# A change to a kernel

A Trainium2 kernel in raw Bass. Each change is traced through the code before it is run; then its result is given, and at the end why.

## The inputs

From the reference program:

~~~python
D_MODEL = 2048
BATCH = 1
SEQ = 256
DEPTH = 1
HEAD_DIM = 64
N_FOX_HEADS = 16
N_DIL_HEADS = 16
FOX_WIDTH = N_FOX_HEADS * HEAD_DIM
DIL_WIDTH = N_DIL_HEADS * HEAD_DIM
MIX_WIDTH = FOX_WIDTH + DIL_WIDTH
ROPE_THETA = 500000.0
ROPE_DIM = HEAD_DIM // 4
DILATED_PAIRS = ((128, 1), (512, 4), (2048, 16))
Q_BLOCK = 128
PEER_HEADS = 8
PEER_N_KEYS = 128
PEER_N_EXPERTS = PEER_N_KEYS * PEER_N_KEYS
PEER_KEY_DIM = 256
PEER_HALF = PEER_KEY_DIM // 2
PEER_TOPK = 16
PEER_TOKEN_BLOCK = 128
RMS_EPS = 1e-6
IN_COLS = 3 * FOX_WIDTH + N_FOX_HEADS + 3 * DIL_WIDTH
MIX_WIDTH_2 = D_MODEL
SWA_WIDTH = 3 * MIX_WIDTH_2 // 8
SWA_HEADS = SWA_WIDTH // HEAD_DIM
SWA_KV_HEADS = SWA_HEADS // 3
SWA_GROUP = SWA_HEADS // SWA_KV_HEADS
WINDOW = 128
SWA_BLOCK = 128
REL_BUCKETS = 32
REL_MAX_DIST = 128
GLA_WIDTH = 3 * MIX_WIDTH_2 // 8
GLA_HEADS = 4
GLA_DV = GLA_WIDTH // GLA_HEADS
GLA_DK = GLA_DV // 2
GLA_LOWRANK = 16
GLA_CHUNK = 64
GATE_NORMALIZER = 16.0
GATE_LOG_MIN = -1.0
def setup_inputs(seed=0):
    out = dict(first_inputs(seed))
    for name, value in second_inputs(seed + 1).items():
        if name != "x":
            out[name + "_2"] = value
    return out
def setup_inputs(seed=0):
    import zlib
    import numpy as np
    out = dict(_drawn_inputs(seed))
    spreads = {}
    factors = {'fox_out_gain': 4.153,
     'dil_out_gain': 3.711,
     'ffn_norm_gain': 22.267,
     'swa_sinks_2': 8.0,
     'gla_gate_b_2': 3.729,
     'gla_norm_2': 10.525,
     'sb_out_norm_2': 8.475,
     'swa_out_norm_2': 4.149,
     'norm_mlp_2': 2.997}
    for name, (base, spread) in spreads.items():
        noise = np.random.default_rng([zlib.crc32(name.encode()), seed]).standard_normal(out[name].shape)
        drawn = base * np.exp(spread * noise) if base else spread * noise
        out[name] = __import__('jax').numpy.asarray(drawn.astype(out[name].dtype))
    for name, factor in factors.items():
        out[name] = (out[name] * factor).astype(out[name].dtype)
    return out
~~~

## The kernel

This version passes the check below. Parts that the changes do not touch are left out, as marked.

~~~python
from contextlib import ExitStack
import numpy as np
import concourse.bass as bass
from concourse import mybir
ALU = mybir.AluOpType
ACT = mybir.ActivationFunctionType
F32 = mybir.dt.float32
F32R = mybir.dt.float32r
BF16 = mybir.dt.bfloat16
U32 = mybir.dt.uint32
AX = mybir.AxisListType.X
# ... lines 12 to 17 stand in the diff
EPS = 1e-6
NEG = -1e30
SUB = 8
RING = 4
WIDE = 512
IN1 = 6160
FQ, FK, FV, FG, DQ, DK, DV = 0, 1024, 2048, 3072, 3088, 4112, 5136
FOX_H = DIL_H = 16
IN2 = 5136
BQ, BK, BV, BL, AQ, AK, AV, BR, CQ, CK, CV = 0, 384, 768, 1536, 1552, 2320, 2576, 2832, 3600, 4112, 4624
SWA_H, SWA_G = 12, 3
GLA_H, GLA_K, GLA_V, GLA_R = 4, 96, 192, 16
# ... lines 30 to 32 left out
N1, NB1 = 440, 14
N2, NB2 = 428, 12
PEER_ROUNDS, MLP_ROUNDS = 8, 4
C_IDENT, C_IOTA = 0, 128
# ... lines 37 to 39 left out
TW = 383
# ... lines 41 to 83 left out
def build(nc, a, out):
    ctx = ExitStack()
    with ctx:
        def sb(name, shape, dt=F32, stack=ctx):
            return stack.enter_context(nc.sbuf_tensor(name, shape, dt))
        def sem(name):
            return ctx.enter_context(nc.semaphore(name))
# ... lines 91 to 97 left out
        stats = sb("stats", [P, 4, 16])
        big = sb("big", [P, 18464])
        proj1 = big[:, 0:NT * IN1].rearrange("p (t n) -> p t n", t=NT)
        proj2 = big[:, 0:NT * IN2].rearrange("p (t n) -> p t n", t=NT)
        mix = big[:, 12320:16416].rearrange("p (t n) -> p t n", t=NT)
        gain = big[:, 16416:18464]
# ... lines 104 to 112 left out
        last_gain = big[:, 0:D]
# ... lines 114 to 131 left out
        hid = big[:, 17184:18208].rearrange("p (t n) -> p t n", t=NT)
        with ExitStack() as part:
            x_hi = sb("x_hi", [P, KT, S], F32R, part)
            x_lo = sb("x_lo", [P, KT, S], F32R, part)
# ... lines 136 to 141 stand in the diff
            one2 = sb("one2", [P, 4, 3, 8, HALF_J], BF16, part)
# ... lines 143 to 164 left out
            buck = sb("buck", [33, TW + 1], F32, part)
            rel = sb("rel", [33, SWA_H], F32, part)
            relrow = sb("relrow", [SWA_H, TW + 1], F32, part)
# ... lines 168 to 181 left out
        ps = ctx.enter_context(nc.psum_tensor("ps", [P, 8, 512], F32))
# ... lines 183 to 185 left out
        ident = fix[:, C_IDENT:C_IDENT + P]
        iota = fix[:, C_IOTA:C_IOTA + P]
        def KC(at, n=P):
            return kc[:, at:at + n]
        raw_loaded = [sem(f"raw_loaded{i}") for i in range(RING)]
        hi_made, lo_made, chunk_used = sem("hi_made"), sem("lo_made"), sem("chunk_used")
        copied_out, added_out = sem("copied_out"), sem("added_out")
# ... lines 193 to 195 left out
        fix_loaded, kc_loaded, x_loaded = sem("fix_loaded"), sem("kc_loaded"), sem("x_loaded")
        gain_loaded, small_loaded, stats_set = sem("gain_loaded"), sem("small_loaded"), sem("stats_set")
        rows_stored, bias_loaded = sem("rows_stored"), sem("bias_loaded")
        squared, var_made, rooted, normed = sem("squared"), sem("var_made"), sem("rooted"), sem("normed")
        x_turned, x_hi_made, x_lo_made = sem("x_turned"), sem("x_hi_made"), sem("x_lo_made")
# ... lines 201 to 207 left out
        masks_made, rel_ready, rel_made, row_copied = sem("masks_made"), sem("rel_ready"), sem("rel_made"), sem("row_copied")
# ... lines 209 to 213 left out
        gla_abs, gla_soft, gla_log = sem("gla_abs"), sem("gla_soft"), sem("gla_log")
        gla_sum, gla_exp, gla_ops = sem("gla_sum"), sem("gla_exp"), sem("gla_ops")
        gla_dec, gla_decexp = sem("gla_dec"), sem("gla_decexp")
        gt_made, gt_copied, gs_made, gs_masked = sem("gt_made"), sem("gt_copied"), sem("gs_made"), sem("gs_masked")
        gd_made, state_made, go_made, go_copied = sem("gd_made"), sem("state_made"), sem("go_made"), sem("go_copied")
# ... lines 219 to 225 stand in the diff
        for name, nb, kind in (("in1", NB1, "act"), ("out1", 4, "add"), ("query", 4, "act"),
                               ("peer", 8 * PEER_ROUNDS, "both"),
# ... lines 228 to 233 left out
        def after(name):
            b, x, y, nb = sections[name]
            kind = {"in1": (1, 0), "query": (1, 0), "in2": (1, 0), "out1": (0, 1), "out2": (0, 1)}.get(name, (.5, .5))
            return b + nb, x + int(nb * kind[0]), y + int(nb * kind[1])
        def bank(parity, t):
            return 2 * parity + t
        def over_blocks(eng, nb, block, first=2, last=0):
            first = 4 if nb == 4 else first
# ... lines 242 to 256 left out
        def static(v):
            return isinstance(v, int)
        whole = [(0, D)]
        mix1_segs = [(0, 1024), (1024, 1024)]
# ... lines 261 to 266 stand in the diff
            def load(B, c, src):
                q = SUB * B + c
                if not static(q) or q >= RING:
                    sp.wait_ge(lo_made, q - RING + 1)
                n = src.shape[1] * src.shape[2]
                sp.dma_start(raw[:, c % RING, 0:n], src.rearrange("p k n -> p (k n)")).then_inc(raw_loaded[c % RING], 16)
            def gemm(name, w):
                b0, _, _, nb = sections[name]
                def blk(b, parity):
                    for c in range(SUB):
                        load(b0 + b, c, w[b, c])
                over_blocks(sp, nb, blk)
            def rounds(name, first_round, count, w_in, w_out):
                b0 = sections[name][0]
                def one(r):
                    for i in range(8):
                        for c in range(SUB):
                            w = w_in if i < 4 else w_out
                            load(b0 + 8 * r + i, c, w[4 * (first_round + r) + i % 4, c])
# ... lines 286 to 291 stand in the diff
            b0 = sections["peer"][0]
# ... lines 293 to 306 left out
            with sp.Fori(0, 4) as r:
                phase(True, 8, r + 4)
# ... lines 309 to 317 stand in the diff
            def step(ins):
                steps[0] += 1
                ins.then_inc(pool_step, 1)
                pool.wait_ge(pool_step, steps[0])
# ... lines 322 to 328 stand in the diff
            pool.wait_ge(fix_loaded, 16)
            nc.gpsimd.memset(pick[:], 0.0).then_inc(pick_made, 1)
            pool.wait_ge(pick_made, 1)
# ... lines 332 to 341 stand in the diff
            for half in range(2):
                base = 32 * half
                def batch(n, slot, half=half, base=base):
                    pool.wait_ge(is2_made, base + n + 1)
                    at = bass.ds(8 * n, 8)
                    for part in range(3):
                        last = nc.gpsimd.tensor_tensor(
                            one2[:, slot, part], is2[:, slot],
                            gate_b[:, part, at].unsqueeze(2).to_broadcast([P, 8, HALF_J]), ALU.mult)
                    last.then_inc(one2_made, 1)
# ... lines 352 to 361 stand in the diff
            nc.gpsimd.memset(rel[32:33, :], 1.0).then_inc(rel_ready, 1)
            pool.dma_start(kc[:], a["kc"]).then_inc(kc_loaded, 16)
            pool.dma_start(rel[0:32, :], a["rel_bias_2"]).then_inc(small_loaded, 16)
            pool.dma_start(buck[:], a["buck"]).then_inc(small_loaded, 16)
            pool.dma_start(gw[0:GLA_R, :], a["gla_gate_w_2"][0]).then_inc(small_loaded, 16)
            pool.dma_start(gw[32:33, :], a["gla_gate_b_2"]).then_inc(small_loaded, 16)
            spread(sinks[:], a["swa_sinks_2"][0]).then_inc(small_loaded, 16)
            pool.wait_ge(row_copied, 1)
            for p in range(4):
                pool.dma_start(rel_rows[:, 32 * p:32 * p + 32, :],
                               relrow[:].unsqueeze(1).to_broadcast([SWA_H, 32, TW + 1])).then_inc(rows_stored, 16)
            pool.wait_ge(rows_stored, 64)
# ... lines 374 to 387 stand in the diff
            act.wait_ge(raw_loaded[c % RING], 16 * (2 * B + c // RING + 1))
            if not static(q) or q >= RING:
                act.wait_ge(chunk_used, q - RING + 1)
            act.activation(w_hi[:, c % RING, 0:2 * n], raw[:, c % RING, 0:2 * n], ACT.Copy).then_inc(hi_made, 1)
        def split_lo(dve, B, c, n):
            q = SUB * B + c
            dve.wait_ge(hi_made, q + 1)
            nc.vector.tensor_tensor(w_lo[:, c % RING, 0:2 * n], raw[:, c % RING, 0:2 * n],
                                    w_hi[:, c % RING, 0:2 * n].bitcast(F32), ALU.subtract).then_inc(lo_made, 1)
        @block.scalar
        def _(act):
            steps = [0]
            def step(ins):
# ... lines 401 to 456 stand in the diff
                                before = h0 + 4 * r + i - 1
                                if not static(before) or before > 0:
                                    act.wait_ge(hid_turned, before)
                                for t in range(NT):
                                    last = act.activation(hid[:, t], ps[:, bank((i - 1) % 2, t), :], func)
                                last.then_inc(copied_out, 1)
                            split_hi(act, B, c, WIDE)
                            if c == 4 and 2 <= i <= 4:
                                split_hidden(r, i - 2)
                            if c == 7 and i == 4:
                                split_hidden(r, 3)
                def split_hidden(r, i):
                    pair = ps[:, 4 + 2 * (i % 2):6 + 2 * (i % 2), :].rearrange("p b n -> p (b n)")
                    act.wait_ge(hid_turned, h0 + 4 * r + i + 1)
                    act.activation(pair, pair, ACT.Square).then_inc(hid_full, 1)
# ... lines 472 to 478 stand in the diff
                act.wait_ge(qk_turned, i + 1)
                if i >= 2:
                    act.wait_ge(scored, i - 1)
                act.activation(qkT[:, i % 2, :], ps[0:HD, 6 + i % 2, :], ACT.Copy).then_inc(qk_copied, 1)
            def exp_head(i, sink=None):
# ... lines 484 to 487 left out
                src, scale = (ps[:, 4 + i % 2], HD ** -0.5) if sink is None else (biased[:, i % 2], 1.0)
# ... lines 489 to 494 left out
                last.then_inc(exp_made, 1)
# ... lines 496 to 504 stand in the diff
            act.wait_ge(cum_made, 1)
            act.activation(c8[:], ps[0:16, 0, 0:S], ACT.Copy, scale=8.0).then_inc(cum_copied, 1)
            for n in range(FOX_H + DIL_H + 1):
                if n < FOX_H + DIL_H:
# ... lines 509 to 519 stand in the diff
                act.activation(pqT[:, 2 * g:2 * g + 2, :].rearrange("p k s -> p (k s)"), ps[:, 4 + g % 2, :],
                               ACT.Copy).then_inc(pq_copied, 1)
# ... lines 522 to 526 left out
            b0, c0, _, _ = sections["peer"]
# ... lines 528 to 602 left out
# ... lines 603 to 615 stand in the diff
                    act.activation(blT[0:GLA_R, :], ps[0:GLA_R, 4, 0:S], ACT.Copy).then_inc(bl_copied, 1)
# ... lines 617 to 628 left out
# ... lines 629 to 636 stand in the diff
                if n >= 0:
# ... lines 638 to 640 left out
                    act.activation(qdT[:, 2:4, :].rearrange("p a s -> p (a s)"), ps[0:GLA_K, 4, 0:S], ACT.Copy).then_inc(gt_copied, 1)
                n = gla_step(pos, 17)
                if n >= 0:
                    hh, t = divmod(n, NT)
# ... lines 645 to 651 stand in the diff
# ... lines 652 to 654 left out
            first = FOX_H + DIL_H + SWA_H
            for n in range(SB_H + 4):
# ... lines 657 to 663 left out
                if 3 <= n <= SB_H + 2:
# ... lines 665 to 677 stand in the diff
            steps = [0]
            def step(ins):
# ... lines 680 to 723 stand in the diff
                        split_lo(dve, b0 + b, c, n)
# ... lines 725 to 732 stand in the diff
# ... lines 733 to 737 left out
# ... lines 738 to 743 stand in the diff
                            split_lo(dve, B, c, WIDE)
                            if c == 4 and 2 <= i <= 4:
                                rest(r, i - 2)
                            if c == 7 and i == 4:
                                rest(r, 3)
# ... lines 749 to 752 left out
            def max_head(i):
# ... lines 754 to 756 left out
                s, src = hs[:, i % 4], ps[:, 4 + i % 2]
# ... lines 758 to 760 left out
            def max_swa(i):
# ... lines 762 to 764 left out
                s, src, dst = hs[:, i % 4], ps[:, 4 + i % 2], biased[:, i % 2]
# ... lines 766 to 784 left out
            def out_head(i, at, sink=False):
# ... lines 786 to 790 left out
                for t in range(NT):
                    last = V.tensor_scalar(mix[:, t, at:at + HD], ps[:, 2 + i % 2, HD * t:HD * t + HD],
# ... lines 793 to 801 stand in the diff
            step(V.tensor_scalar(fg[:, 1], fg[:, 0], -1.0, None, ALU.mult))
# ... lines 803 to 829 left out
            for n in range(1, FOX_H + DIL_H + 3):
# ... lines 831 to 834 left out
                if n >= 3:
                    i = n - 3
# ... lines 837 to 847 stand in the diff
# ... lines 848 to 936 left out
            def phase(up, nd, nu, prev_up, fill_next, half, extra=None):
                for i in range(4):
                    B = b0 + 4 * (nd + nu) + i
# ... lines 940 to 964 left out
            def beside(base, half):
                def extra(pos):
# ... lines 967 to 984 left out
# ... lines 985 to 994 stand in the diff
# ... lines 995 to 1005 left out
                if pos == 11:
# ... lines 1007 to 1010 left out
                    V.tensor_tensor(k_inv, k_inv, proj2[:, :, BK:BK + 384], ALU.mult).then_inc(gla_ops, 1)
                if pos == 13:
                    dve.wait_ge(gla_exp, 2)
# ... lines 1014 to 1021 stand in the diff
                        step(V.tensor_scalar(e, e, 1.0, None, ALU.add))
# ... lines 1023 to 1027 left out
                if n >= 0:
# ... lines 1029 to 1041 left out
                    else:
                        V.scalar_tensor_tensor(out=state[:, 3], in0=state[:, 2], scalar=g_dec[:, 4 * hh + 2:4 * hh + 3],
                                               in1=ps[0:GLA_K, 6, 0:GLA_V], op0=ALU.mult,
                                               op1=ALU.add).then_inc(state_made, 1)
                n = gla_step(pos, 16)
# ... lines 1047 to 1053 stand in the diff
            dve.wait_ge(small_loaded, 16 * 7)
# ... lines 1055 to 1063 left out
            for n in range(1, SB_H + 6):
# ... lines 1065 to 1086 left out
                if 4 <= n <= SB_H + 3:
# ... lines 1088 to 1090 left out
                    V.tensor_tensor(sbw[:, i % 4, 2 * P:3 * P], sbw[:, i % 4, 2 * P:3 * P], KC(K_STRICT),
                                    ALU.mult).then_inc(sb_w, 1)
                if n >= 6:
                    i = n - 6
                    g = i1 + i
                    dve.wait_ge(pv_made, g + 1)
# ... lines 1097 to 1125 stand in the diff
                    k = 2 * c + kk
                    wh = w_hi[:, c % RING, kk * n:kk * n + n]
                    wl = w_lo[:, c % RING, kk * n:kk * n + n]
                    for t in range(NT):
                        o = ps[:, bank(parity, t), 0:n]
                        xh, xl = hi[:, k, t * P:t * P + P], lo[:, k, t * P:t * P + P]
                        mm(o, xh, wh, start=(k == 0), stop=False)
                        mm(o, xh, wl, start=False, stop=False)
                        last = mm(o, xl, wh, start=False, stop=(k == KT - 1))
# ... lines 1135 to 1143 stand in the diff
                        chunk(b0 + b, parity, c, n, x_hi, x_lo)
                        if extra and static(b) and b >= 4:
                            extra(SUB * (b - 4) + c)
                over_blocks(pe, nb, blk, first, last)
            def rounds(name, h0, count):
                b0, acts, adds, _ = sections[name]
# ... lines 1150 to 1159 left out
                def one(r, first):
                    for i in range(8):
# ... lines 1162 to 1167 stand in the diff
                            pe.wait_ge(added_out, adds + 4 * r + (i - 5 if i >= 6 else i - 1))
                        for c in range(SUB):
                            if i == 4 and c % 2 == 0:
                                if c == 4:
                                    turn_hidden(r, 3)
                                pe.wait_ge(hid_lo, h0 + 4 * r + c // 2 + 1)
                            chunk(b0 + 8 * r + i, i % 2, c, WIDE, x_hi if i < 4 else a_hi, x_lo if i < 4 else a_lo)
                        if 1 <= i < 4:
                            turn_hidden(r, i - 1)
# ... lines 1177 to 1208 left out
            def pv(i, due, count, pT, v0, v1):
# ... lines 1210 to 1213 left out
                mm(o[:, 0:HD], pT[:, 0:P], v0, start=True, stop=True)
# ... lines 1215 to 1221 stand in the diff
            mm(ps[0:16, 0, 0:P], lf[:, 0, :], KC(K_UTRI), start=True, stop=True)
            mm(ps[0:16, 0, P:S], lf[:, 0, :], KC(K_ONES), start=True, stop=False)
            mm(ps[0:16, 0, P:S], lf[:, 1, :], KC(K_UTRI), start=False, stop=True).then_inc(cum_made, 1)
# ... lines 1225 to 1231 left out
            for n in range(heads + 3):
# ... lines 1233 to 1244 left out
                if n >= 3:
# ... lines 1246 to 1254 stand in the diff
                if g >= 2:
# ... lines 1256 to 1272 left out
            b0, c0, d0, _ = sections["peer"]
# ... lines 1274 to 1316 left out
            def beside(base, half):
                def extra(pos):
# ... lines 1319 to 1335 left out
            phase(True, 8, 4, False, True)
# ... lines 1337 to 1347 stand in the diff
                        last = pe.transpose(ps[0:GLA_R, 4, t * P:t * P + P], proj2[:, t, BL:BL + GLA_R], ident)
# ... lines 1349 to 1354 stand in the diff
                    last.then_inc(gpre_made, 1)
# ... lines 1356 to 1420 left out
            for n in range(SB_H + 6):
# ... lines 1422 to 1433 left out
                if 3 <= n <= SB_H + 2:
# ... lines 1435 to 1442 left out
                    mm(o[:, S:3 * P], KC(K_SUF), l1[:, S:3 * P], start=True, stop=True).then_inc(sb_sum, 1)
                if 5 <= n <= SB_H + 4:
# ... lines 1445 to 1454 stand in the diff
    return w.reshape(k // 256, 2, P, m // n, n).transpose(3, 0, 2, 1, 4)
# ... lines 1456 to 1485 left out
~~~

## The check

Each version is built for the chip and then run in the instruction-level simulator with its race detector on. The run must end, and the outputs must be finite and agree with the reference within bounds. A version can fail by a data race, a semaphore race, a deadlock, NaN or inf, wrong values, a read of memory that it has not written, or a refusal by the build. The simulator fills memory that was never written with NaN and refuses most reads of bytes that still belong to an earlier tile. The race detector takes semaphore waits and drains, with what follows from them, as order. Queue order serves between TensorE's matmuls and transposes, except in the row-tile case below; on another engine it does not order a compute instruction's write after an earlier compute instruction's read, whatever the distance. It also counts as data races, when nothing orders them, two engines on one PSUM bank and 32-partition quadrant, reads included; two matmuls from different row tiles of one tiling mode into one bank and quadrant; and two Pool instructions in which different Q7 cores both read or both write the same 16 partitions, the cores being counted from each operand's start partition. A wait on an engine's compute instruction covers its earlier compute instructions. Most reads of SBUF or PSUM bytes last written under another tensor's name are refused, padding included.

## Change 1, to the kernel above

~~~diff
--- before.py
+++ after.py
@@ -12,6 +12,7 @@
 P = 128
 S = 256
 NT = S // P
+NQ = 4
 D = 2048
 KT = D // P
 HD = 64
@@ -136,6 +137,11 @@
             a_hi = sb("a_hi", [P, KT, S], F32R, part)
             a_lo = sb("a_lo", [P, KT, S], F32R, part)
         with ExitStack() as part:
+            gain3 = sb("gain3", [P, D], F32, part)
+            sb("between", [P, D], F32, part)
+            sb("between2", [P, D], F32, part)
+            gain4 = sb("gain4", [P, D], F32, part)
+        with ExitStack() as part:
             sb("beside", [P, 2 * KT * S], F32, part)
             one1 = sb("one1", [P, 4, 8, P], BF16, part)
             is2 = sb("is2", [P, 4, 8, HALF_J], BF16, part)
@@ -219,7 +225,7 @@
         sb_abs, sb_soft, sb_log, sb_sum = sem("sb_abs"), sem("sb_soft"), sem("sb_log"), sem("sb_sum")
         sb_add, sb_exp, sb_w = sem("sb_add"), sem("sb_exp"), sem("sb_w")
         qdT_cleared = sem("qdT_cleared")
-        br_exp, mixed2 = sem("br_exp"), sem("mixed2")
+        br_exp = sem("br_exp")
         out_stored = sem("out_stored")
         sections = {}
         blocks = acts = adds = 0
@@ -261,6 +267,16 @@
         mix2_segs = [(0, 768)] + [(768 + GLA_V * i, GLA_V) for i in range(GLA_H)] + [(1536, 512)]
         norms = [(h, mix, whole), (mix, mix, mix1_segs), (h, mix, whole), (h, h, whole),
                  (h, mix, whole), (mix, mix, mix2_segs), (h, mix, whole), (h, h, whole)]
+        gains = [gain, gain, gain, gain3[:], gain4[:], gain, gain, last_gain]
+        def pieces(k, q):
+            for n, (at, w) in enumerate(norms[k][2]):
+                lo, hi = max(at, q * WIDE), min(at + w, (q + 1) * WIDE)
+                if lo < hi:
+                    yield lo, hi - lo, n
+        widths = {"in1": N1, "in2": N2}
+        AHEAD = 4
+        NORM_OF = {"in1": 0, "out1": 1, "query": 2, "in2": 4, "out2": 5, "mlp": 6}
+        TURNS = {"in1": 0, "out1": 1, "query": 2, "in2": 3, "out2": 4, "mlp": 5}
         block = ctx.enter_context(nc.Block())
         @block.sync
         def _(sp):
@@ -286,6 +302,8 @@
                 one(0)
                 with sp.Fori(1, count) as r:
                     one(r)
+            for t in range(NT):
+                sp.dma_start(h[:, t], a["x"][0, t * P:(t + 1) * P, :]).then_inc(x_loaded, 16)
             gemm("in1", a["w_in"])
             gemm("out1", a["w_out"])
             gemm("query", a["peer_query"])
@@ -309,9 +327,11 @@
             gemm("in2", a["w_in_2"])
             gemm("out2", a["w_out_2"])
             rounds("mlp", 0, MLP_ROUNDS, a["w_mlp_in_2"], a["w_mlp_out_2"])
-            sp.wait_ge(normed, NT * len(norms))
-            sp.dma_start(out[0].rearrange("(t p) d -> p t d", p=P), h[:]).then_inc(out_stored, 16)
-            sp.wait_ge(out_stored, 16)
+            for q in range(NQ):
+                sp.wait_ge(normed, NQ * (len(norms) - 1) + q + 1)
+                at = slice(q * WIDE, (q + 1) * WIDE)
+                sp.dma_start(out[0].rearrange("(t p) d -> p t d", p=P)[:, :, at], h[:, :, at]).then_inc(out_stored, 16)
+            sp.wait_ge(out_stored, 16 * NQ)
         @block.gpsimd
         def _(pool):
             steps = [0]
@@ -322,7 +342,6 @@
             def spread(dst, row):
                 return pool.dma_start(dst, row.partition_broadcast(P))
             pool.dma_start(fix[:], a["fix"]).then_inc(fix_loaded, 16)
-            pool.dma_start(h[:], a["x"][0].rearrange("(t p) d -> p t d", p=P)).then_inc(x_loaded, 16)
             spread(gain, a["attn_norm_gain"][0]).then_inc(gain_loaded, 16)
             pool.dma_start(kc[:], a["kc"]).then_inc(kc_loaded, 16)
             spread(fbias[:], a["forget_bias"][0]).then_inc(small_loaded, 16)
@@ -332,10 +351,10 @@
             for at in (0, 32, 64):
                 nc.gpsimd.tensor_copy(pick[at:at + 16], fix[at:at + 16, C_IDENT + at:C_IDENT + at + 16].unsqueeze(2)
                                       .to_broadcast([16, FOX_H, S])).then_inc(pick_made, 1)
-            pool.wait_ge(normed, NT * 1)
+            pool.wait_ge(normed, NQ * 1)
             spread(gain[:, 0:1024], a["fox_out_gain"][0]).then_inc(gain_loaded, 16)
             spread(gain[:, 1024:2048], a["dil_out_gain"][0]).then_inc(gain_loaded, 16)
-            pool.wait_ge(normed, NT * 2)
+            pool.wait_ge(normed, NQ * 2)
             spread(gain, a["ffn_norm_gain"][0]).then_inc(gain_loaded, 16)
             pool.wait_ge(chunk_used, SUB * after("query")[0])
             pool.dma_start(skT, a["peer_sub_keys"]).then_inc(small_loaded, 16)
@@ -352,10 +371,10 @@
                 with pool.Fori(0, 8) as i:
                     for slot in range(4):
                         batch(4 * i + slot, slot)
+            pool.wait_ge(chunk_used, SUB * (sections["peer"][0] + 48))
+            spread(gain3[:], a["final_norm_gain"]).then_inc(gain_loaded, 16)
+            spread(gain4[:], a["norm_mix_2"][0]).then_inc(gain_loaded, 16)
             pool.wait_ge(added_out, after("peer")[2])
-            spread(gain, a["final_norm_gain"]).then_inc(gain_loaded, 16)
-            pool.wait_ge(normed, NT * 4)
-            spread(gain, a["norm_mix_2"][0]).then_inc(gain_loaded, 16)
             step(nc.gpsimd.memset(gw[:], 0.0))
             step(nc.gpsimd.memset(blT[:], 0.0))
             step(nc.gpsimd.memset(blT[32:33, :], 1.0))
@@ -374,14 +393,14 @@
             sheared = rel_rows.rearrange("h q x -> h (q x)")[:, 127:127 + P * TW]
             sheared = sheared.rearrange("h (q x) -> q h x", x=TW)[:, :, 0:S]
             pool.dma_start(bias_t[:], sheared).then_inc(bias_loaded, 16)
-            pool.wait_ge(normed, NT * 5)
+            pool.wait_ge(normed, NQ * 5)
             spread(gain[:, 0:768], a["swa_out_norm_2"][0]).then_inc(gain_loaded, 16)
             for i in range(GLA_H):
                 spread(gain[:, 768 + GLA_V * i:768 + GLA_V * (i + 1)], a["gla_norm_2"][0]).then_inc(gain_loaded, 16)
             spread(gain[:, 1536:2048], a["sb_out_norm_2"][0]).then_inc(gain_loaded, 16)
-            pool.wait_ge(normed, NT * 6)
+            pool.wait_ge(normed, NQ * 6)
             spread(gain, a["norm_mlp_2"][0]).then_inc(gain_loaded, 16)
-            pool.wait_ge(normed, NT * 7)
+            pool.wait_ge(normed, NQ * 7)
             spread(last_gain, a["norm_final_2"]).then_inc(gain_loaded, 16)
         def split_hi(act, B, c, n):
             q = SUB * B + c
@@ -401,56 +420,89 @@
                 steps[0] += 1
                 ins.then_inc(act_step, 1)
                 act.wait_ge(act_step, steps[0])
-            def norm(k):
+            def squares(k, quarters=range(NQ)):
                 src, _, segs = norms[k]
-                if k in (0,):
-                    act.wait_ge(x_loaded, 16)
-                if k in (1,):
+                if k == 1:
                     act.wait_ge(head_out, FOX_H + DIL_H)
-                if k in (2, 3, 6, 7):
-                    act.wait_ge(added_out, after({2: "out1", 3: "peer", 6: "out2", 7: "mlp"}[k])[2])
-                if k == 4:
-                    act.wait_ge(normed, NT * 4)
                 if k == 5:
                     act.wait_ge(head_out, FOX_H + DIL_H + SWA_H + SB_H)
-                    act.wait_ge(go_copied, GLA_H * NT)
-                last = None
+                if len(segs) == 1:
+                    junk = hid if k == 3 else mix
+                    for q in quarters:
+                        if k in (2, 3, 6, 7):
+                            act.wait_ge(added_out, after({2: "out1", 3: "peer", 6: "out2", 7: "mlp"}[k])[2] - 3 + q)
+                        if k == 4:
+                            act.wait_ge(normed, NQ * 3 + q + 1)
+                        for t in range(NT):
+                            if k == 0 and q == 0:
+                                act.wait_ge(x_loaded, 16 * NT)
+                            cols = slice(q * WIDE, (q + 1) * WIDE)
+                            last = act.activation(junk[:, t, 0:WIDE] if k == 3 else junk[:, t, cols], src[:, t, cols],
+                                                  ACT.Square, accum_out=stats[:, 0, t * 8 + q:t * 8 + q + 1])
+                        if k == 3 and q < NQ - 1:
+                            step(last)
+                    if NQ - 1 in quarters:
+                        last.then_inc(squared, 1)
+                    return
                 for t in range(NT):
                     for n, (at, w) in enumerate(segs):
                         last = act.activation(ps_flat[:, t * D + at:t * D + at + w], src[:, t, at:at + w],
                                               ACT.Square, accum_out=stats[:, 0, t * 8 + n:t * 8 + n + 1])
                 last.then_inc(squared, 1)
+            def roots(k):
                 act.wait_ge(var_made, k + 1)
                 act.activation(stats[:, 2, :], stats[:, 1, :], ACT.Sqrt).then_inc(rooted, 1)
-            def turn_hi(k):
+            def ahead(name, chunks):
+                for c in chunks:
+                    split_hi(act, sections[name][0], c, widths.get(name, WIDE))
+            def open_section(k, name):
                 for g in range(8):
+                    if name == "in1" and g < AHEAD:
+                        ahead(name, (g,))
                     act.wait_ge(x_turned, 8 * k + g + 1)
                     act.activation(x_hi[:, 2 * g:2 * g + 2, :].rearrange("p k s -> p (k s)"), ps[:, 4 + g % 2, :],
                                    ACT.Copy).then_inc(x_hi_made, 1)
+                    if AHEAD <= g + 1 < SUB:
+                        split_hi(act, sections[name][0], g + 1, widths.get(name, WIDE))
             def drain(B, parity, n, dst):
                 act.wait_ge(chunk_used, SUB * (B + 1))
                 for t in range(NT):
                     last = act.activation(dst(t), ps[:, bank(parity, t), 0:n], ACT.Copy)
                 last.then_inc(copied_out, 1)
-            def gemm(name, n, dst, first=2, last=0, extra=None):
+            def gemm(name, n, dst, then=None, then_norm=None, first=2, last=0, extra=None):
                 b0, _, _, nb = sections[name]
                 def place(b):
                     return lambda t: dst[:, t, bass.ds(b * n, n)]
                 def blk(b, parity):
+                    if static(b) and b == 0:
+                        open_section(TURNS[name], name)
+                        return
                     for c in range(SUB):
-                        if c == 3 and dst is not None and not (static(b) and b == 0):
+                        if c == 3 and dst is not None:
                             drain(b0 + b - 1, 1 - parity, n, place(b - 1))
                         split_hi(act, b0 + b, c, n)
                         if extra and static(b) and b >= 4:
                             extra(SUB * (b - 4) + c)
                 over_blocks(act, nb, blk, first, last)
+                if then_norm:
+                    squares(then_norm, range(NQ - 1))
+                if then:
+                    ahead(then, range(AHEAD - 1))
                 if dst is not None:
                     drain(b0 + nb - 1, 1, n, place(nb - 1))
+                if then:
+                    ahead(then, (AHEAD - 1,))
+                if then_norm:
+                    squares(then_norm, (NQ - 1,))
+                    roots(then_norm)
             def rounds(name, h0, count, func):
                 b0 = sections[name][0]
-                def one(r):
+                def one(r, first=False):
                     for i in range(8):
                         B = b0 + 8 * r + i
+                        if first and i == 0:
+                            open_section(TURNS[name], name)
+                            continue
                         for c in range(SUB):
                             if c == 3 and 1 <= i <= 4:
                                 act.wait_ge(chunk_used, SUB * B)
@@ -472,7 +524,7 @@
                     act.wait_ge(hid_full, h0 + 4 * r + i + 1)
                     act.activation(a_hi[:, 4 * i:4 * i + 4, :].rearrange("p k s -> p (k s)"), pair,
                                    ACT.Copy).then_inc(hid_hi, 1)
-                one(0)
+                one(0, True)
                 with act.Fori(1, count) as r:
                     one(r)
             def copy_qk(i):
@@ -496,9 +548,9 @@
             act.wait_ge(fix_loaded, 16)
             act.activation(ident_b[:], ident, ACT.Copy).then_inc(masks_made, 1)
             act.wait_ge(stats_set, 1)
-            norm(0)
-            turn_hi(0)
-            gemm("in1", N1, proj1)
+            squares(0)
+            roots(0)
+            gemm("in1", N1, proj1, then="out1")
             act.wait_ge(gate_abs, 1)
             step(act.activation(fg[:, 2], fg[:, 1], ACT.Exp, scale=-1.0))
             act.activation(fg[:, 3], fg[:, 2], ACT.Ln, bias=1.0).then_inc(gate_soft, 1)
@@ -509,11 +561,9 @@
                     copy_qk(n)
                 if n >= 1:
                     exp_head(n - 1)
-            norm(1)
-            turn_hi(1)
-            gemm("out1", WIDE, None)
-            norm(2)
-            turn_hi(2)
+            squares(1)
+            roots(1)
+            gemm("out1", WIDE, None, then="query", then_norm=2)
             gemm("query", WIDE, pq)
             for g in range(8):
                 act.wait_ge(pq_turned, g + 1)
@@ -603,13 +653,17 @@
             with act.Fori(0, 2) as r:
                 phase(True, 8, r + 5, True, True)
             phase(True, 8, 7, True, False, more=False)
-            norm(3)
-            act.wait_ge(rel_made, 1)
-            act.activation(relrow[:], ps[0:SWA_H, 0, 0:TW + 1], ACT.Copy).then_inc(row_copied, 1)
-            act.wait_ge(row_copied, 1)
-            norm(4)
-            turn_hi(3)
+            squares(3, range(NQ - 1))
+            ahead("in2", range(AHEAD - 1))
+            ahead("in2", (AHEAD - 1,))
+            squares(3, (NQ - 1,))
+            roots(3)
+            squares(4)
+            roots(4)
             def gla(pos):
+                if pos == 3:
+                    act.wait_ge(rel_made, 1)
+                    act.activation(relrow[:], ps[0:SWA_H, 6, 0:TW + 1], ACT.Copy).then_inc(row_copied, 1)
                 if pos == 6:
                     act.wait_ge(bl_turned, 1)
                     act.wait_ge(pool_step, 3)
@@ -629,8 +683,8 @@
                 if pos == 14:
                     act.wait_ge(gla_dec, 1)
                     act.activation(g_dec, ps[0:GLA_K, 4, 0:4 * GLA_H], ACT.Exp).then_inc(gla_decexp, 1)
-                if pos in (49, 53):
-                    t = (pos - 49) // 4
+                if pos in (48, 56):
+                    t = (pos - 48) // 8
                     act.wait_ge(copied_out, sections["in2"][1] + 9)
                     act.activation(proj2[:, t, BQ:BQ + 768], proj2[:, t, BR:BR + 768], ACT.Exp, scale=-1.0).then_inc(br_exp, 1)
                 n = gla_step(pos, 15)
@@ -645,7 +699,7 @@
                     act.wait_ge(go_made, n + 1)
                     act.activation(mix[:, t, 768 + GLA_V * hh:768 + GLA_V * (hh + 1)], ps[:, 7, 0:GLA_V],
                                    ACT.Copy).then_inc(go_copied, 1)
-            gemm("in2", N2, proj2, 8, 2, gla)
+            gemm("in2", N2, proj2, "out2", None, 8, 2, gla)
             for n in range(FOX_H + DIL_H, FOX_H + DIL_H + SWA_H + 1):
                 if n < FOX_H + DIL_H + SWA_H:
                     copy_qk(n)
@@ -665,13 +719,12 @@
                     i = n - 3
                     act.wait_ge(sb_add, i + 1)
                     act.activation(sbw[:, i % 4], sbb[:, i % 4], ACT.Exp).then_inc(sb_exp, 1)
-            norm(5)
-            turn_hi(4)
-            gemm("out2", WIDE, None)
-            norm(6)
-            turn_hi(5)
+            squares(5)
+            roots(5)
+            gemm("out2", WIDE, None, then="mlp", then_norm=6)
             rounds("mlp", 4 * PEER_ROUNDS, MLP_ROUNDS, ACT.Relu)
-            norm(7)
+            squares(7)
+            roots(7)
         @block.vector
         def _(dve):
             V = nc.vector
@@ -680,44 +733,64 @@
                 steps[0] += 1
                 ins.then_inc(dve_step, 1)
                 dve.wait_ge(dve_step, steps[0])
-            gains_due = [16, 48, 64, 80, 96, 192, 208, 224]
-            def norm(k):
-                src, dst, segs = norms[k]
+            gains_due = [16, 48, 64, 96, 96, 192, 208, 224]
+            def norm_scale(k):
+                segs = norms[k][2]
                 dve.wait_ge(squared, k + 1)
+                var, ssq = (stats[:, n].rearrange("p (t n) -> p t n", t=NT) for n in (1, 0))
                 if len(segs) == 1:
-                    V.tensor_scalar(stats[:, 1, :], stats[:, 0, :], 1.0 / D, EPS, ALU.mult, ALU.add).then_inc(var_made, 1)
+                    step(V.tensor_reduce(var[:, :, 0], ssq[:, :, 0:NQ], AX, ALU.add))
+                    V.tensor_scalar(var[:, :, 0:1], var[:, :, 0:1], 1.0 / D, EPS, ALU.mult, ALU.add).then_inc(var_made, 1)
                 elif len(segs) == 2:
                     V.tensor_scalar(stats[:, 1, :], stats[:, 0, :], 1.0 / 1024, EPS, ALU.mult, ALU.add).then_inc(var_made, 1)
                 else:
-                    var, ssq = (stats[:, n].rearrange("p (t n) -> p t n", t=NT) for n in (1, 0))
                     V.tensor_scalar(var[:, :, 0:1], ssq[:, :, 0:1], 1.0 / 768, EPS, ALU.mult, ALU.add)
                     V.tensor_scalar(var[:, :, 5:6], ssq[:, :, 5:6], 1.0 / 512, EPS, ALU.mult, ALU.add)
                     V.tensor_scalar(var[:, :, 1:5], ssq[:, :, 1:5], 1.0 / GLA_V, EPS, ALU.mult, ALU.add).then_inc(var_made, 1)
                 dve.wait_ge(rooted, k + 1)
                 step(V.reciprocal(stats[:, 3, :], stats[:, 2, :]))
                 dve.wait_ge(gain_loaded, gains_due[k])
+            def norm_quarter(k, q):
+                src, dst, _ = norms[k]
                 for t in range(NT):
-                    for n, (at, w) in enumerate(segs):
+                    for at, w, n in pieces(k, q):
                         last = V.scalar_tensor_tensor(out=dst[:, t, at:at + w], in0=src[:, t, at:at + w],
                                                       scalar=stats[:, 3, t * 8 + n:t * 8 + n + 1],
-                                                      in1=(last_gain if k == 7 else gain)[:, at:at + w], op0=ALU.mult, op1=ALU.mult)
-                    last.then_inc(normed, 1)
-                dve.wait_ge(normed, NT * (k + 1))
-            def turn_lo(k):
+                                                      in1=gains[k][:, at:at + w], op0=ALU.mult, op1=ALU.mult)
+                if k == 5 and q in (1, 2):
+                    step(last)
+                    lo, hi = max(768, q * WIDE), min(1536, (q + 1) * WIDE)
+                    last = V.tensor_tensor(mix[:, :, lo:hi], mix[:, :, lo:hi], proj2[:, :, BQ + lo - 768:BQ + hi - 768], ALU.mult)
+                last.then_inc(normed, 1)
+            def ahead(name, chunks):
+                for c in chunks:
+                    split_lo(dve, sections[name][0], c, widths.get(name, WIDE))
+            def open_section(k, norm, name):
+                norm_scale(norm)
+                norm_quarter(norm, 0)
                 for g in range(8):
+                    if g < NQ - 1:
+                        norm_quarter(norm, g + 1)
+                    if name == "in1" and g < AHEAD:
+                        ahead(name, (g,))
                     dve.wait_ge(x_hi_made, 8 * k + g + 1)
                     V.tensor_tensor(x_lo[:, 2 * g:2 * g + 2, :].rearrange("p k s -> p (k s)"), ps[:, 4 + g % 2, :],
                                     x_hi[:, 2 * g:2 * g + 2, :].rearrange("p k s -> p (k s)").bitcast(F32),
                                     ALU.subtract).then_inc(x_lo_made, 1)
+                    if AHEAD <= g + 1 < SUB:
+                        split_lo(dve, sections[name][0], g + 1, widths.get(name, WIDE))
             def add_block(B, parity, at):
                 dve.wait_ge(chunk_used, SUB * (B + 1))
                 for t in range(NT):
                     last = V.tensor_tensor(h[:, t, at * WIDE:(at + 1) * WIDE], ps[:, bank(parity, t), :],
                                            h[:, t, at * WIDE:(at + 1) * WIDE], ALU.add)
                 last.then_inc(added_out, 1)
-            def gemm(name, n, adds, first=2, last=0, extra=None):
+            def gemm(name, n, adds, then=None, first=2, last=0, extra=None):
                 b0, _, _, nb = sections[name]
                 def blk(b, parity):
+                    if static(b) and b == 0:
+                        open_section(TURNS[name], NORM_OF[name], name)
+                        return
                     for c in range(SUB):
                         if c == 3 and adds and b > 0:
                             add_block(b0 + b - 1, 1 - parity, b - 1)
@@ -725,8 +798,12 @@
                         if extra and static(b) and b >= 4:
                             extra(SUB * (b - 4) + c)
                 over_blocks(dve, nb, blk, first, last)
+                if then:
+                    ahead(then, range(AHEAD - 1))
                 if adds:
                     add_block(b0 + nb - 1, 1, nb - 1)
+                if then:
+                    ahead(then, (AHEAD - 1,))
             def rounds(name, h0, count):
                 b0 = sections[name][0]
                 def rest(r, i):
@@ -738,6 +815,9 @@
                 def one(r, first):
                     for i in range(8):
                         B = b0 + 8 * r + i
+                        if first and i == 0:
+                            open_section(TURNS[name], NORM_OF[name], name)
+                            continue
                         for c in range(SUB):
                             if c == 3 and (i >= 5 or (i == 0 and not first)):
                                 add_block(B - 1, (i - 1) % 2, (i - 5) % 4 if i else 3)
@@ -793,9 +873,7 @@
                                            s[:, 3, t:t + 1], None, ALU.mult)
                 last.then_inc(head_out, 1)
             V.memset(stats[:], 1.0).then_inc(stats_set, 1)
-            norm(0)
-            turn_lo(0)
-            gemm("in1", N1, False)
+            gemm("in1", N1, False, "out1")
             dve.wait_ge(copied_out, after("in1")[1])
             dve.wait_ge(small_loaded, 16)
             step(V.tensor_tensor(fg[:, 0], proj1[:, :, FG:FG + 16], fbias[:].unsqueeze(1).to_broadcast([P, NT, 16]), ALU.add))
@@ -837,11 +915,7 @@
                     out_head(i, HD * i)
                 if FOX_H < n <= FOX_H + DIL_H:
                     count_head(n - 1)
-            norm(1)
-            turn_lo(1)
-            gemm("out1", WIDE, True)
-            norm(2)
-            turn_lo(2)
+            gemm("out1", WIDE, True, "query")
             gemm("query", WIDE, False)
             def best(v, i, vals, work):
                 step(V.max(v[:, 0:8], vals))
@@ -985,10 +1059,12 @@
             with dve.Fori(0, 2) as r:
                 phase(True, 8, r + 5, True, True, 1)
             phase(True, 8, 7, True, False, 1)
+            ahead("in2", range(AHEAD - 1))
             add_block(b0 + 63, 1, 3)
-            norm(3)
-            norm(4)
-            turn_lo(3)
+            ahead("in2", (AHEAD - 1,))
+            norm_scale(3)
+            for q in range(NQ):
+                norm_quarter(3, q)
             def gla(pos):
                 if pos == 5:
                     dve.wait_ge(bl_turned, 1)
@@ -1014,8 +1090,8 @@
                     step(V.tensor_tensor(g_tmp, k_end[:, :, 1], proj2[:, :, BK:BK + 384], ALU.mult))
                     V.tensor_scalar(k_end[:, :, 0], g_tmp, KC(K_HALF, 1), None, ALU.mult)
                     V.tensor_scalar(k_end[:, :, 1], g_tmp, KC(K_HALF + 1, 1), None, ALU.mult).then_inc(gla_ops, 1)
-                if 50 <= pos < 58:
-                    t, part = divmod(pos - 50, 4)
+                if pos >= 49 and pos % 2:
+                    t, part = divmod((pos - 49) // 2, 4)
                     e, r = proj2[:, t, BQ:BQ + 768], proj2[:, t, BR:BR + 768]
                     if part == 0:
                         dve.wait_ge(br_exp, t + 1)
@@ -1047,7 +1123,7 @@
                 if n >= 0:
                     dve.wait_ge(gs_made, n + 1)
                     V.tensor_tensor(g_sc, ps[:, 5, 0:P], KC(K_GTRI), ALU.mult).then_inc(gs_masked, 1)
-            gemm("in2", N2, False, 8, 2, gla)
+            gemm("in2", N2, False, "out2", 8, 2, gla)
             dve.wait_ge(copied_out, after("in2")[1])
             dve.wait_ge(kc_loaded, 32)
             V.tensor_copy(mask_b[:], KC(K_MASK, 3 * P)).then_inc(masks_made, 1)
@@ -1097,29 +1173,33 @@
                     for t in range(NT):
                         last = V.tensor_copy(mix[:, t, 1536 + HD * i:1536 + HD * i + HD], ps[:, 2 + g % 2, HD * t:HD * t + HD])
                     last.then_inc(head_out, 1)
-            norm(5)
-            for t in range(NT):
-                V.tensor_tensor(mix[:, t, 768:1536], mix[:, t, 768:1536], proj2[:, t, BQ:BQ + 768], ALU.mult).then_inc(mixed2, 1)
-            turn_lo(4)
-            gemm("out2", WIDE, True)
-            norm(6)
-            turn_lo(5)
+            gemm("out2", WIDE, True, "mlp")
             rounds("mlp", 4 * PEER_ROUNDS, MLP_ROUNDS)
-            norm(7)
+            norm_scale(7)
+            for q in range(NQ):
+                norm_quarter(7, q)
         @block.tensor
         def _(pe):
             mm = pe.matmul
-            def turn(k, due):
-                due()
-                for g in range(8):
-                    if g >= 2 or k > 0:
-                        pe.wait_ge(x_lo_made, 8 * k + g - 1)
-                    for kk in range(2):
-                        for t in range(NT):
-                            at = 2 * g + kk
-                            last = pe.transpose(ps[:, 4 + g % 2, kk * S + t * P:kk * S + t * P + P],
-                                                mix[:, t, at * P:at * P + P], ident)
-                    last.then_inc(x_turned, 1)
+            def turn(k, norm, g):
+                if g % 2 == 0:
+                    pe.wait_ge(normed, NQ * norm + g // 2 + 1)
+                if g >= 2 or k > 0:
+                    pe.wait_ge(x_lo_made, 8 * k + g - 1)
+                for kk in range(2):
+                    for t in range(NT):
+                        at = 2 * g + kk
+                        last = pe.transpose(ps[:, 4 + g % 2, kk * S + t * P:kk * S + t * P + P],
+                                            mix[:, t, at * P:at * P + P], ident)
+                last.then_inc(x_turned, 1)
+            def open_section(k, norm, name):
+                turn(k, norm, 0)
+                turn(k, norm, 1)
+                for c in range(SUB):
+                    pe.wait_ge(x_lo_made, 8 * k + c + 1)
+                    chunk(sections[name][0], 0, c, widths.get(name, WIDE), x_hi, x_lo)
+                    if c + 2 < SUB:
+                        turn(k, norm, c + 2)
             def chunk(B, parity, c, n, hi, lo):
                 pe.wait_ge(lo_made, SUB * B + c + 1)
                 for kk in range(2):
@@ -1135,9 +1215,11 @@
                 last.then_inc(chunk_used, 1)
             def gemm(name, k, n, kind, first=2, last=0, extra=None):
                 b0, acts, adds, nb = sections[name]
-                pe.wait_ge(x_lo_made, 8 * k + 8)
                 sem_, base = (copied_out, acts) if kind == "act" else (added_out, adds)
                 def blk(b, parity):
+                    if static(b) and b == 0:
+                        open_section(k, NORM_OF[name], name)
+                        return
                     if not static(b) or b >= 2:
                         pe.wait_ge(sem_, base + b - 1)
                     for c in range(SUB):
@@ -1162,6 +1244,9 @@
                         if i < 2 and first:
                             pe.wait_ge(copied_out, acts)
                             pe.wait_ge(added_out, adds)
+                            if i == 0:
+                                open_section(TURNS[name], NORM_OF[name], name)
+                                continue
                         elif 2 <= i < 6:
                             pe.wait_ge(copied_out, acts + 4 * r + i - 1)
                         else:
@@ -1215,7 +1300,6 @@
                 mm(o[:, HD:2 * HD], pT[:, P:2 * P], v0, start=True, stop=False)
                 mm(o[:, HD:2 * HD], pT[:, 2 * P:3 * P], v1, start=False, stop=True).then_inc(pv_made, 1)
             pe.wait_ge(fix_loaded, 16)
-            turn(0, lambda: pe.wait_ge(normed, NT * 1))
             gemm("in1", 0, N1, "act")
             pe.wait_ge(gate_log, 1)
             lf = fg[:, 0]
@@ -1246,9 +1330,7 @@
                     i = n - 3
                     at = FV + HD * i if i < FOX_H else DV + HD * (i - FOX_H)
                     pv(i, p_copied, i + 1, probT[:, i % 2], proj1[:, 0, at:at + HD], proj1[:, 1, at:at + HD])
-            turn(1, lambda: pe.wait_ge(normed, NT * 2))
             gemm("out1", 1, WIDE, "add")
-            turn(2, lambda: pe.wait_ge(normed, NT * 3))
             gemm("query", 2, WIDE, "act")
             pe.wait_ge(copied_out, after("query")[1])
             for g in range(8):
@@ -1337,11 +1419,11 @@
             with pe.Fori(0, 2) as r:
                 phase(True, 8, r + 5, True, True)
             phase(True, 8, 7, True, False)
-            pe.wait_ge(rel_ready, 1)
-            pe.wait_ge(small_loaded, 16 * 7)
-            mm(ps[0:SWA_H, 0, 0:TW + 1], rel[:], buck[:], start=True, stop=True).then_inc(rel_made, 1)
-            turn(3, lambda: pe.wait_ge(normed, NT * 5))
             def gla(pos):
+                if pos == 0:
+                    pe.wait_ge(rel_ready, 1)
+                    pe.wait_ge(small_loaded, 16 * 7)
+                    mm(ps[0:SWA_H, 6, 0:TW + 1], rel[:], buck[:], start=True, stop=True).then_inc(rel_made, 1)
                 if pos == 3:
                     pe.wait_ge(copied_out, sections["in2"][1] + 4)
                     for t in range(NT):
@@ -1349,6 +1431,7 @@
                     last.then_inc(bl_turned, 1)
                 if pos == 4:
                     pe.wait_ge(bl_copied, 1)
+                    pe.wait_ge(row_copied, 1)
                     pe.wait_ge(pool_step, 3)
                     for t in range(NT):
                         last = mm(ps[:, 5 + t, 0:384], blT[:, t * P:t * P + P], gw[:], start=True, stop=True)
@@ -1445,10 +1528,7 @@
                     i = n - 5
                     at = CV + HD * i
                     pv(i1 + i, sb_w, i + 1, sbw[:, i % 4], proj2[:, 0, at:at + HD], proj2[:, 1, at:at + HD])
-            turn(4, lambda: pe.wait_ge(mixed2, NT))
             gemm("out2", 4, WIDE, "add")
-            turn(5, lambda: pe.wait_ge(normed, NT * 7))
-            pe.wait_ge(x_lo_made, 48)
             rounds("mlp", 4 * PEER_ROUNDS, MLP_ROUNDS)
 def blocks_of(w, n):
     k, m = w.shape
~~~

### Trace

1. Hunks in order.
- Buffers: `NQ = 4`; `gain3`, `between`, `between2`, `gain4`, each [128,2048] F32 (8 KiB), in a closed stack over `x_hi`/`x_lo`. `mixed2` goes.
- Tables: `gains`, `pieces`, `widths`, `TURNS`, `NORM_OF`.
- SP: `h` arrives in two DMAs on `x_loaded`; the output leaves in four.
- Pool: `normed` counts move from NT to NQ; `gain3`/`gain4` are loaded during peer; one `normed` wait goes.
- ACT and DVE: norms split into squares, roots, scale and quarters; junk goes to `mix` or `hid`; splits run ahead; block 0 becomes `open_section`.
- GLA: the `rel` matmul moves to bank 6 at pos 0 and its copy to pos 3; `br_exp` moves to pos 48 and 56; gating moves to odd positions from 49.
- PE: turns interleave with block 0's chunks; the `due` waits go.

2. Addresses of `gain3` and `gain4`. `x_hi` and `x_lo` are 16·256·4 = 16 KiB each. So `gain3` is bytes 0..8K (`x_hi` k 0..7) and `gain4` is 24..32K (`x_lo` k 8..15). The part with `one1` starts with a 32 KiB `beside`, so it skips both. The peak stays below the 64 KiB of the x/a part. Is `x_hi` still read when the DMA lands? Pool waits `chunk_used >= SUB*(peer+48)`. The up phases left are `phase(True, 8, r+4)`, with B = b0+4·12 and up; eight rounds of the other direction have ended by then. The printed names put the x-side matmuls in those, and the wait covers them.

3. Is `gain4` overwritten while norm 4 reads it? DVE writes `x_lo[:, 2g:2g+2]`, 512 floats. Group 4 covers `gain4[:,0:512]`, group 5 512..1024, group 6 1024..1536, group 7 the rest. DVE queue order gives no write-after-read order. Quarter q increments `normed` to 17+q. PE waits for that at turn 2q, then `x_turned`, then ACT `x_hi_made`, and DVE waits on `x_hi_made` before each write. Group 4 needs quarter 0 (turn 0), group 5 quarter 1 (turn 2), group 6 quarter 2 (turn 4), group 7 quarter 3 (turn 6). Each is ordered. `gain3` is overwritten by ACT groups 0..3 after `normed` 17, while its reads end at 16.

4. Gain counts: 16; +32 = 48; +16 = 64; +32 = 96 for both norms 3 and 4; +96 = 192; 208; 224. They match `gains_due`. Both loads in flight are awaited by their total, so neither can stand in for the other. The load for norm 5 starts after `normed` 20, after the wait on 96.

5. Block 0 by hand, k=0. ACT splits chunks 0..3 at g=0..3; DVE does the same after quarters 1..3. PE: turn 0, turn 1, wait `x_lo_made` 1, chunk 0, turn 2 (normed 2, x_lo_made 1). ACT at g=3 waits `x_turned` 4, issued after chunk 1, then splits chunk 4, which needs `chunk_used` 1. Last split: ACT at g=6 waits turn 6, issued after chunk 4, then splits chunk 7, needing `chunk_used` 4. DVE quarter 3 is issued at g=2, before turn 6 needs it. No cycle.

6. Ahead splits. Chunk 2 of the next section needs `chunk_used` SUB*B-1 and chunk 3 needs SUB*B; PE reaches both without the next section. ACT's `squares(k, range(3))` waits for adds 1..3 of the last four; for out1, DVE makes them inside blocks 1..3 before its own ahead splits. The fourth add comes after DVE's chunks 0..2, whose `hi_made` ACT issues before waiting for it. No cycle. Peer has the same order.

7. PE writes banks 0,1 in block 0 of a new section: is the last drain finished? In query, turn 0 waits `normed` 9, which follows `squared` 3, which follows all four adds. In2 follows `normed` 17 likewise; mlp also waits for `added_out`. Banks 2,3 in block 1 are covered by the same chain.

8. Stats. The removed `dve.wait_ge(normed...)` ordered reads of `stats[:,3]` before the next reciprocal. Norm 3 to norm 4 is the closest pair: ACT `squares(4)` waits `normed` 13..16, then `squared` 5, and DVE waits for that. This also orders `h` between quarter(3) and quarter(4). The reduce is [P,2,4] to [P,2], stepped before the scale reads it; slots t*8+0..3 are written by the four accumulations.

9. Junk destinations. `mix` junk for norm 2 begins once out1 block 0 was added, after PE's turns. `hid` junk for norm 3 reuses 512 columns, hence `step(last)` between quarters; q=3 follows q=2's step. `hid` lies inside `gain`, but norm 3 uses `gain3`, and the next `gain` load waits `normed` 20. Whether any remaining up phase reads `hid` lies in omitted lines; the printed code suggests none.

10. Norm 5 drops `go_copied >= 8`, so ACT reads `mix` that ACT wrote. Later ACT exponentials increment `exp_made`, which feed `head_out`, which ACT awaits. A wait on a later ACT instruction covers the earlier copy. In quarter 1 DVE scales 512..1024, steps, then gates 768..1024 with `proj2` 0..256; quarter 2 gates 1024..1536 with 256..768. `normed` rises only on the gate multiply, so PE reads gated values.

11. Rel. PE writes bank 6 at pos 0; ACT copies at pos 3; PE at pos 4 waits `row_copied` before using banks 5 and 6. PE's pos-3 transpose uses bank 4, so there is no bank conflict, the hazard the Trainium skill's PSUM page describes. Could `rel` or `buck` lie under `x_hi`, now written before this read? `relrow` follows them in their stack and its DMA read could run during the old turn, so `relrow` is clear of the x region, and `rel` and `buck` likely are too. Pool no longer waits for norm 3, but `added_out` covers PE's and DVE's peer work.

12. Gating: in2 passes positions 48..63 in its last two blocks. At pos 48 ACT has drained blocks 0..8, count 9, covering BR up to column 3600 < 9·428. DVE's odd positions 49..55 serve t=0 and 57..63 serve t=1, after ACT's 48 and 56. `divmod((63-49)//2,4)` = (1,3): all parts run.

13. Input and output. `x_loaded` reaches 32, awaited as 16*NT. Output quarters wait `normed` 29..32; the final wait is 64. The positional arguments of `gemm("in2", ...)` match both new signatures.

14. The riskiest new access is DVE's `x_lo` write over `gain4`, closed by `pe.wait_ge(normed, NQ * norm + g // 2 + 1)` through `x_hi_made`. What remains is the omitted peer use of `hid` and of the x region. No fault follows from the printed lines, so a pass is forecast.

Verdict before the run: it passes the check (chance of passing: 77 in 100).

### Result

The version passed the check.

## Why change 1 passed

A near version failed with a semaphore race:

~~~text
SemaphoreRace: DVE (I-10489) waits for semaphore $118 gain_loaded >= 80, which can be met by Pool (I-3079) (incremented it to 80) and also by Pool (I-3080) (incremented it to 96): on hardware the wait may pass after either.
~~~

From that version to this one:

~~~diff
--- before.py
+++ after.py
@@ -734,5 +734,5 @@
                 ins.then_inc(dve_step, 1)
                 dve.wait_ge(dve_step, steps[0])
-            gains_due = [16, 48, 64, 80, 96, 192, 208, 224]
+            gains_due = [16, 48, 64, 96, 96, 192, 208, 224]
             def norm_scale(k):
                 segs = norms[k][2]
~~~

The easiest place to break was the wait that admits norm 3 to `gain3`. Pool now issues the `gain3` and `gain4` loads back to back, both on `gain_loaded`, with nothing between them. Before this change `pool.wait_ge(normed, NT * 4)` stood between the two loads, so a due count of 80 could only mean that the first had landed.

The semaphore stands at 64 before the pair, so the two loads take it to 96. The near version still had 80 for norm 3. Its message says that `gain_loaded >= 80` "can be met by Pool (I-3079) (incremented it to 80) and also by Pool (I-3080) (incremented it to 96)".

The Trainium skill's DMA page gives the chip's reason. A DMA's 16 increments come from engines that finish independently, so two DMAs in flight on one semaphore can fill a partial count before the first has landed.

With `gains_due = [16, 48, 64, 96, 96, 192, 208, 224]`, norm 3 waits for the total of both loads, which only their full completion gives. The next `gain_loaded` increments come after `pool.wait_ge(normed, NQ * 5)`. DVE can only satisfy that after its own wait on 96, so no later load can stand in. The effect of the 80 on a chip is not run.

The trace in hindsight. Step 4 decided it: it recounted 64 + 32 = 96 and said "Both loads in flight are awaited by their total, so neither can stand in for the other". That is exactly the point the near version broke. Step 14 named the `x_lo` write over `gain4` as the riskiest access instead; its ordering in step 3 also holds. Step 2 (which peer phases still read the x region), step 9 (`hid` in the remaining phases), step 11 (where `rel` and `buck` lie) and parts of steps 10 and 12 rested on left-out lines or inference. The pass settles those doubts for the simulator only.

To carry over. When a change removes the wait between two DMA loads that share one semaphore, recount every due value: unless the second load's increments are still ordered after the wait or after the first load's increments, a wait on the total that the first load alone would reach no longer identifies that load, and only the sum of both is safe.
